# A change to a kernel

A Trainium2 kernel in Tile. Each change is traced through the code before it is run; then its result is given, and at the end why.

## The reference

~~~python
import math
import jax, jax.numpy as jnp
from jax import lax
import numpy as np
D_MODEL = 1024
BATCH = 1
SEQ = 1024
DEPTH = 1
HEAD_DIM = 64
MIX_WIDTH = D_MODEL
A_HEADS = (MIX_WIDTH // 2) // HEAD_DIM
A_KV_HEADS = 2
A_GROUP = A_HEADS // A_KV_HEADS
B_HEADS = (MIX_WIDTH // 2) // HEAD_DIM
WINDOW = 128
BLOCK = 128
D_FF = 4 * D_MODEL
EPS = 1e-6
A_Q_W = A_HEADS * HEAD_DIM
A_KV_W = A_KV_HEADS * HEAD_DIM
B_W = B_HEADS * HEAD_DIM
IN_SPLITS = tuple(np.cumsum([A_Q_W, A_KV_W, A_KV_W, B_W, B_W, B_W]).tolist())
IN_WIDTH = A_Q_W + 2 * A_KV_W + 3 * B_W + B_HEADS
kernel_name = "hybrid_swa_sinks_fox_sqrelu"
def rmsnorm(x, g):
    x32 = x.astype(jnp.float32)
    y = x32 * lax.rsqrt(jnp.mean(x32 * x32, axis=-1, keepdims=True) + EPS)
    return (y * g.astype(jnp.float32)).astype(x.dtype)
def alibi_slopes(n):
    return jnp.exp2(-(8.0 / n) * (jnp.arange(n, dtype=jnp.float32) + 1.0))
def swa_sinks_attention(q, k, v, sinks):
    b, s, _, d = q.shape
    nb = s // BLOCK
    scale = 1.0 / math.sqrt(d)
    qb = q.reshape(b, nb, BLOCK, A_KV_HEADS, A_GROUP, d)
    pad = ((0, 0), (BLOCK, 0), (0, 0), (0, 0))
    kp = jnp.pad(k, pad).reshape(b, nb + 1, BLOCK, A_KV_HEADS, d)
    vp = jnp.pad(v, pad).reshape(b, nb + 1, BLOCK, A_KV_HEADS, d)
    kb = jnp.concatenate([kp[:, :-1], kp[:, 1:]], axis=2)
    vb = jnp.concatenate([vp[:, :-1], vp[:, 1:]], axis=2)
    scores = jnp.einsum('bnqkgd,bnskd->bnkgqs', qb, kb).astype(jnp.float32) * scale
    qpos = BLOCK + jnp.arange(BLOCK)
    kpos = jnp.arange(2 * BLOCK)
    dist = qpos[:, None] - kpos[None, :]
    band = (dist >= 0) & (dist < WINDOW)
    first_pad = (jnp.arange(nb) == 0)[:, None, None] & (kpos < BLOCK)[None, None, :]
    valid = band[None] & ~first_pad
    slopes = alibi_slopes(A_HEADS).reshape(A_KV_HEADS, A_GROUP)
    alibi = -slopes[:, :, None, None] * dist.astype(jnp.float32)[None, None]
    scores = scores + alibi[None, None]
    scores = jnp.where(valid[None, :, None, None], scores, -jnp.inf)
    sink = sinks.astype(jnp.float32).reshape(1, 1, A_KV_HEADS, A_GROUP, 1, 1)
    m = jnp.maximum(jnp.max(scores, axis=-1, keepdims=True), sink)
    p = jnp.exp(scores - m)
    denom = jnp.sum(p, axis=-1, keepdims=True) + jnp.exp(sink - m)
    p = (p / denom).astype(v.dtype)
    out = jnp.einsum('bnkgqs,bnskd->bnqkgd', p, vb)
    return out.reshape(b, s, A_HEADS, d)
def forgetting_attention(q, k, v, log_f):
    b, s, h, d = q.shape
    nb = s // BLOCK
    scale = 1.0 / math.sqrt(d)
    c = jnp.cumsum(log_f, axis=1)
    c_keys = jnp.transpose(c, (0, 2, 1))
    qb = jnp.moveaxis(q.reshape(b, nb, BLOCK, h, d), 1, 0)
    cb = jnp.moveaxis(c.reshape(b, nb, BLOCK, h), 1, 0)
    kpos = jnp.arange(s)
    def block_step(args):
        qi, ci, i = args
        sc = jnp.einsum('bqhd,bshd->bhqs', qi, k).astype(jnp.float32) * scale
        bias = jnp.transpose(ci, (0, 2, 1))[..., None] - c_keys[:, :, None, :]
        qpos = i * BLOCK + jnp.arange(BLOCK)
        causal = kpos[None, :] <= qpos[:, None]
        sc = jnp.where(causal[None, None], sc + bias, -jnp.inf)
        p = jax.nn.softmax(sc, axis=-1).astype(v.dtype)
        return jnp.einsum('bhqs,bshd->bqhd', p, v)
    out = lax.map(block_step, (qb, cb, jnp.arange(nb)))
    return jnp.moveaxis(out, 0, 1).reshape(b, s, h, d)
def setup_inputs(seed: int = 0) -> dict:
    key = jax.random.key(seed)
    ks = jax.random.split(key, 14)
    f32 = jnp.float32
    x = jax.random.normal(ks[0], (BATCH, SEQ, D_MODEL), f32)
    attn_norm_g = 1.0 + 0.02 * jax.random.normal(ks[1], (D_MODEL,), f32)
    w_in = jax.random.normal(ks[2], (D_MODEL, IN_WIDTH), f32) * D_MODEL ** -0.5
    b_forget = 2.0 + 0.5 * jax.random.normal(ks[3], (B_HEADS,), f32)
    q_norm_a = 1.0 + 0.02 * jax.random.normal(ks[4], (HEAD_DIM,), f32)
    k_norm_a = 1.0 + 0.02 * jax.random.normal(ks[5], (HEAD_DIM,), f32)
    sink_logits = 0.5 * jax.random.normal(ks[6], (A_HEADS,), f32)
    q_norm_b = 1.0 + 0.02 * jax.random.normal(ks[7], (HEAD_DIM,), f32)
    k_norm_b = 1.0 + 0.02 * jax.random.normal(ks[8], (HEAD_DIM,), f32)
    w_out = jax.random.normal(ks[9], (MIX_WIDTH, D_MODEL), f32) * MIX_WIDTH ** -0.5
    mlp_norm_g = 1.0 + 0.02 * jax.random.normal(ks[10], (D_MODEL,), f32)
    w_up = jax.random.normal(ks[11], (D_MODEL, D_FF), f32) * D_MODEL ** -0.5
    w_down = jax.random.normal(ks[12], (D_FF, D_MODEL), f32) * D_FF ** -0.5
    return {"x": x, "attn_norm_g": attn_norm_g, "w_in": w_in, "b_forget": b_forget,
            "q_norm_a": q_norm_a, "k_norm_a": k_norm_a, "sink_logits": sink_logits,
            "q_norm_b": q_norm_b, "k_norm_b": k_norm_b, "w_out": w_out,
            "mlp_norm_g": mlp_norm_g, "w_up": w_up, "w_down": w_down}
def reference(x, attn_norm_g, w_in, b_forget, q_norm_a, k_norm_a, sink_logits,
              q_norm_b, k_norm_b, w_out, mlp_norm_g, w_up, w_down):
    b, s, _ = x.shape
    for _layer in range(DEPTH):
        xn = rmsnorm(x, attn_norm_g)
        proj = jnp.einsum('bsd,de->bse', xn, w_in)
        qa, ka, va, qb, kb, vb, f_logit = jnp.split(proj, IN_SPLITS, axis=-1)
        qa = rmsnorm(qa.reshape(b, s, A_HEADS, HEAD_DIM), q_norm_a)
        ka = rmsnorm(ka.reshape(b, s, A_KV_HEADS, HEAD_DIM), k_norm_a)
        va = va.reshape(b, s, A_KV_HEADS, HEAD_DIM)
        out_a = swa_sinks_attention(qa, ka, va, sink_logits)
        qb = rmsnorm(qb.reshape(b, s, B_HEADS, HEAD_DIM), q_norm_b)
        kb = rmsnorm(kb.reshape(b, s, B_HEADS, HEAD_DIM), k_norm_b)
        vb = vb.reshape(b, s, B_HEADS, HEAD_DIM)
        log_f = jax.nn.log_sigmoid(f_logit.astype(jnp.float32) + b_forget.astype(jnp.float32))
        out_b = forgetting_attention(qb, kb, vb, log_f)
        mixed = jnp.concatenate([out_a.reshape(b, s, A_Q_W), out_b.reshape(b, s, B_W)], axis=-1)
        x = x + jnp.einsum('bse,ed->bsd', mixed, w_out)
        hn = rmsnorm(x, mlp_norm_g)
        hid = jnp.square(jax.nn.relu(jnp.einsum('bsd,df->bsf', hn, w_up)))
        x = x + jnp.einsum('bsf,fd->bsd', hid, w_down)
    return x
_drawn_inputs = setup_inputs
def setup_inputs(seed=0):
    import zlib
    import numpy as np
    out = dict(_drawn_inputs(seed))
    spreads = {}
    factors = {'attn_norm_g': 4.898,
     'q_norm_a': 8.0,
     'k_norm_a': 8.0,
     'q_norm_b': 8.0,
     'k_norm_b': 8.0,
     'mlp_norm_g': 8.97,
     'sink_logits': 8.0}
    for name, (base, spread) in spreads.items():
        noise = np.random.default_rng([zlib.crc32(name.encode()), seed]).standard_normal(out[name].shape)
        drawn = base * np.exp(spread * noise) if base else spread * noise
        out[name] = __import__('jax').numpy.asarray(drawn.astype(out[name].dtype))
    for name, factor in factors.items():
        out[name] = (out[name] * factor).astype(out[name].dtype)
    return out
~~~

## The kernel

This version passes the check below. Parts that the changes do not touch are left out, as marked.

~~~python
import math
from contextlib import ExitStack, nullcontext
import concourse.bass as bass
import concourse.tile as tile
from concourse import mybir
from concourse._compat import with_exitstack
F32 = mybir.dt.float32
F32R = mybir.dt.float32r
BF16 = mybir.dt.bfloat16
AF = mybir.ActivationFunctionType
ALU = mybir.AluOpType
AX = mybir.AxisListType
PSUM = bass.MemoryType.PSUM
P = 128
D = 1024
S = 1024
KT = D // P
NT = S // P
HD = 64
NH = 8
FF = 4096
NF = FF // P
NJ = NF // 2
EPS = 1e-6
WN = 392
WL = 416
NW = 7
NWARM = 7
HPO = 8000
HPA = 5000
NU = 4
NS = 4
DEPTH = 2
LAST_CS = (slice(0, 256), slice(256, 512))
LAST = (6, 7, 0, 1, 2, 3, 4, 5)
ORDER_B = (0, 2, 1, 3)
ORDER_END = (1, 3, 0, 2)
PACE = (
# ... lines 39 to 44 left out
SPLITS = ((0, 4), (0, 7), (1, 1), (1, 4), (1, 6), (2, 5), (3, 3))
BIG = 1e30
@with_exitstack
def hybrid_layer(
    ctx: ExitStack,
    tc: tile.TileContext,
    xT: bass.AP,
    x: bass.AP,
    vecs: bass.AP,
    w_a0: bass.AP,
    w_a1: bass.AP,
    w_b: bass.AP,
    w_o: bass.AP,
    w_u: bass.AP,
    w_d: bass.AP,
    yT: bass.AP,
):
    nc = tc.nc
    def mm(out, lhsT, rhs, start, stop):
        return nc.tensor.matmul(out, lhsT, rhs, start=start, stop=stop)
    def split(hi, lo, src, hi_eng, lo_eng):
        if hi_eng is nc.scalar:
            hi_eng.copy(hi, src)
        else:
            hi_eng.tensor_copy(hi, src)
        return lo_eng.tensor_tensor(out=lo, in0=src, in1=hi.bitcast(F32), op=ALU.subtract)
    def rsqrt(pool, out, t, shape, tag):
        r0 = pool.tile(shape, F32, tag=tag + "r0", name="r0")
        u = pool.tile(shape, F32, tag=tag + "u", name="u")
        nc.scalar.activation(r0, t, AF.Ln)
        nc.scalar.activation(r0, r0, AF.Exp, scale=-0.5)
        nc.vector.tensor_tensor(out=u, in0=r0, in1=r0, op=ALU.mult)
        nc.vector.tensor_tensor(out=u, in0=u, in1=t, op=ALU.mult)
        nc.vector.tensor_scalar(
            out=u, in0=u, scalar1=-0.5, scalar2=1.5, op0=ALU.mult, op1=ALU.add
        )
        nc.vector.tensor_tensor(out=out, in0=r0, in1=u, op=ALU.mult)
    cp = ctx.enter_context(tc.tile_pool(name="cp", bufs=1))
    ident = cp.tile([P, P], F32, name="ident")
    nc.gpsimd.memset(ident, 0.0)
    nc.gpsimd.affine_select(
        out=ident, in_=ident, pattern=[[-1, P]], compare_op=ALU.not_equal,
        fill=1.0, base=0, channel_multiplier=1,
    )
    ones1 = cp.tile([P, 1], F32, name="ones1")
    nc.vector.memset(ones1, 1.0)
    vt = cp.tile([P, 68], F32, name="vt")
# ... lines 92 to 94 left out
    nsnk = cp.tile([P, NH], F32, name="nsnk")
    gqk = cp.tile([P, 2], F32, name="gqk")
    def small_vectors():
        nc.vector.tensor_scalar_mul(nsnk, snk, -1.0)
        for i in range(2):
            nc.vector.tensor_tensor(
                out=gqk[:, i : i + 1], in0=vec[:, 2 * i : 2 * i + 1],
                in1=vec[:, 2 * i + 1 : 2 * i + 2], op=ALU.mult,
            )
        nc.vector.tensor_scalar_mul(gqk, gqk, -0.25 / math.sqrt(HD))
    rstd = cp.tile([P, NT], F32, name="rstd")
    ep2 = cp.tile([P, NT], F32, name="ep2")
    rqk = cp.tile([P, NT, 6], F32, name="rqk")
# ... lines 108 to 114 left out
    nm_a, dn_a = (cp.tile([P, NH, NT], F32, name=name) for name in ("nm_a", "dn_a"))
    dn_b = [cp.tile([P, 2, NT], F32, name=f"dn_b{i}") for i in range(2)]
    o = {"zl": ctx.enter_context(
        tc.tile_pool(name="zl", bufs=1, side="left", reuse_waits="tile")
    )}
    def slot(tag, name, shape, dt=F32, pool=None):
        pool = o[pool or ("zx" if tag == "w6" else "zw" if tag[0] == "w" else "zl")]
        return pool.tile([P] + shape, dt, tag=tag, name=name, bufs=1)
    X = [
# ... lines 124 to 126 left out
    def x_part(j, k, rows):
        c, r0 = divmod(rows.start, 512)
        return X[c][k // 2][:, j, k % 2, r0 : r0 + rows.stop - rows.start]
    st_in = ExitStack()
    wp = st_in.enter_context(tc.tile_pool(name="wp", bufs=1, side="left"))
    at = ExitStack()
    ap1 = at.enter_context(tc.tile_pool(name="ap1", bufs=1, side="right"))
    ap2 = at.enter_context(tc.tile_pool(name="ap2", bufs=1, side="right"))
    ap3 = at.enter_context(tc.tile_pool(name="ap3", bufs=1, side="right"))
    qk_t = lambda name: ap1.tile([P, NT, 384], F32, tag="qk", name=name, bufs=2)
    def w_tiles(n):
        w = wp.tile([P, 2 * WL], F32R, tag="w", name="w", bufs=8)
        wr = wp.tile([P, WN], F32, tag="wr", name="wr", bufs=3)
        lo = 384 if n == 384 else 400
        return wr, w[:, :n], w[:, lo : lo + n]
    st0 = ExitStack()
    ps0 = st0.enter_context(tc.tile_pool(name="ps0", bufs=1, space=PSUM))
    qps = [ps0.tile([P, 512], F32, name=f"qps{t}") for t in range(NT)]
    warm = ap2.tile([P, 512], BF16, tag="u", name="warm", bufs=NU)
    nc.vector.memset(warm, 0.0)
    for _ in range(NWARM):
        mm(qps[7], warm[:, :P], warm, True, True)
    halves = [slice(c * 512, (c + 1) * 512) for c in range(2)]
    for k in range(KT):
        xr = ap2.tile([P, S], F32, tag="s", name="xr", bufs=NS)
        wr, wh, wl = w_tiles(384)
        ga = wr[:, 384:385]
        pieces = (slice(0, 256), slice(256, 512), halves[1]) if k == 0 else halves
        if k == 0:
            nc.sync.dma_start(wr[:, :385], w_a0[:, k, :])
        for i, cs in enumerate(pieces):
            eng = nc.scalar if k == 0 and i == 0 else nc.sync
            eng.dma_start(xr[:, cs], xT[k * P : (k + 1) * P, cs])
            if k and i == 0:
                nc.sync.dma_start(wr[:, :385], w_a0[:, k, :])
        if k == 0:
            nc.scalar.preload_act_table_set("natural_log_exp_and_others")
        if k == 2:
            nc.scalar.dma_start(vt[:, :28], vecs)
        split(wh, wl, wr[:, :384], nc.vector, nc.gpsimd if k else nc.vector)
        for cs in pieces:
            hi, lo = (x_part(j, k, cs) for j in range(2))
            nc.scalar.activation(hi, xr[:, cs], AF.Copy, scale=ga)
            last_x = nc.vector.scalar_tensor_tensor(
                out=lo, in0=xr[:, cs], scalar=ga,
                in1=hi.bitcast(F32), op0=ALU.mult, op1=ALU.subtract,
            )
        if k == 2:
            small_vectors()
        passes = ((0, wh), (0, wl), (1, wh))
        order = (
            [(t, j) for j in range(3) for t in range(NT)] if k == 0
            else [(t, j) for t in (range(NT) if k < KT - 1 else LAST) for j in range(3)]
        )
        for t, j in order:
            part_, w_ = passes[j]
            mm(
                qps[t][:, :384], x_part(part_, k, slice(t * P, (t + 1) * P)), w_,
                k == 0 and j == 0, k == KT - 1 and j == 2,
            )
    q0 = qk_t("q0")
    for t in LAST:
        eng = (nc.vector.tensor_copy, nc.scalar.copy)[t % 2]
        eng(q0[:, t, :], qps[t][:, :384])
    st0.close()
    psa = ExitStack()
    pa = psa.enter_context(tc.tile_pool(name="pa", bufs=1, space=PSUM, reuse_waits="tile"))
    psd = ExitStack()
    pd = psd.enter_context(tc.tile_pool(name="pd", bufs=2, space=PSUM, reuse_waits="tile"))
    copied, squared = [], []
    def load_w(src, n):
        his, los = [], []
        for k in range(KT):
            wr, wh, wl = w_tiles(n)
            nc.sync.dma_start(wr[:, :n], src[:, k, :])
            with ExitStack() as behind:
                for ins in (copied[-1], squared[-1]) if copied and k > 2 else ():
                    behind.enter_context(tc.issue_after(ins))
                behind.enter_context(tc.high_priority(offset=HPO))
                split(wh, wl, wr[:, :n], nc.scalar, nc.gpsimd)
            his.append(wh)
            los.append(wl)
        return his, los
    middle = []
    def proj(w, n, t):
        his, los = w
        ps = pd.tile([P, 512], F32, tag="pd", name="ps")
        tsl = slice(t * P, (t + 1) * P)
        for k in range(KT):
            hi, lo = (x_part(j, k, tsl) for j in range(2))
            mm(ps[:, :n], hi, his[k], k == 0, False)
            mm(ps[:, :n], hi, los[k], False, False)
            pe = mm(ps[:, :n], lo, his[k], False, k == KT - 1)
            if k == KT // 2:
                middle.append(pe.ins)
        return ps
    def qknorm(x, nh, tlo, thi, r=None):
        n = thi - tlo
        w = nh * HD
        ss, r0, u = (
            ap3.tile([P, 16], F32, tag=tag, name=tag, bufs=2)[:, : n * nh]
            for tag in ("ss", "sr0", "su")
        )
        m = n // 2
        for i in range(2):
            sq = ap2.tile([P, 512], F32, tag="sq", name="sq", bufs=1)[:, : m * w]
            xv = x[:, tlo + i * m : tlo + (i + 1) * m, :w]
            square = nc.gpsimd.tensor_tensor(
                out=sq.rearrange("p (t c) -> p t c", t=m), in0=xv, in1=xv, op=ALU.mult
            )
            if i == 0:
                squared.append(square.ins)
            nc.vector.tensor_reduce(
                out=ss[:, i * m * nh : (i + 1) * m * nh],
                in_=sq.rearrange("p (g d) -> p g d", d=HD), axis=AX.X, op=ALU.add,
            )
        th = lambda a: a.rearrange("p (t h) -> p t h", h=nh)
        nc.vector.scalar_tensor_tensor(
            out=th(ss), in0=th(ss), scalar=1.0 / HD,
            in1=ep2[:, tlo:thi].unsqueeze(2).to_broadcast([P, n, nh]),
            op0=ALU.mult, op1=ALU.add,
        )
        nc.scalar.activation(r0, ss, AF.Ln)
        nc.scalar.activation(r0, r0, AF.Exp, scale=-0.5)
        nc.vector.tensor_tensor(out=u, in0=r0, in1=r0, op=ALU.mult)
        nc.vector.tensor_tensor(out=u, in0=u, in1=ss, op=ALU.mult)
        na = nh + (2 if r is not None else 0)
        if r is None:
            rv = ap3.tile([P, 16], F32, tag="r", name="r", bufs=2)[:, : n * nh]
# ... lines 256 to 258 left out
        nc.vector.scalar_tensor_tensor(
            out=rv[:, :, :nh], in0=th(u), scalar=3.0, in1=th(r0),
            op0=ALU.subtract, op1=ALU.mult,
        )
        for t in range(n):
            xt = x[:, tlo + t, : na * HD].rearrange("p (h d) -> p h d", d=HD)
            nc.gpsimd.tensor_tensor(
                out=xt, in0=xt, in1=rv[:, t].unsqueeze(2).to_broadcast([P, na, HD]), op=ALU.mult
            )
    def split_v(src, name):
        v = ap1.tile([P, NT, P], F32R, tag="v", name=name, bufs=2)
        nc.vector.tensor_copy(v[:, :, :HD], src)
        nc.gpsimd.tensor_tensor(
            out=v[:, :, HD:], in0=src, in1=v[:, :, :HD].bitcast(F32), op=ALU.subtract
        )
        return v
    def q_split(hi, lo, src, gain):
        nc.scalar.activation(hi, src, AF.Copy, scale=gain)
        nc.vector.scalar_tensor_tensor(
            out=lo, in0=src, scalar=gain, in1=hi.bitcast(F32), op0=ALU.mult, op1=ALU.subtract
        )
    def turn(x, col, w, c, name):
        pt = pa.tile([P, 512], F32, tag="tr", name=name, bufs=3)
        for j in range(4):
            nc.tensor.transpose(
                pt[:w, j * P : (j + 1) * P], x[:, 4 * c + j, col : col + w], ident
            )
        return pt
    marks = []
    def paced():
        return tc.issue_after(marks[-1]) if marks else nullcontext()
    qa, va = {}, []
    rows_of = [slice(h * HD, (h + 1) * HD) for h in range(2)]
    def tiles_q_a(g, c):
        for j in range(2):
            qa[g, j, c] = ap2.tile([P, 2, 512], F32R, tag="q1", name=f"q1a{g}{j}", bufs=4)
    def make_q_a(g, c, j):
        x, col = (((q0, 0), (q3, 0)), ((q3, P), (q3, 2 * P)))[g][j]
        q1 = qa[g, j, c]
        pt = turn(x, col, P, c, "ptq")
        for h in range(2):
            r, ro = rows_of[h], rows_of[1 - h]
            q_split(q1[r, h, :], q1[ro, h, :], pt[r, :], gqk[r, 0:1])
    def make_q_b(x, p):
        q1 = [ap2.tile([P, S], F32R, tag="q1", name=f"q1b{p}{h}", bufs=4) for h in range(2)]
        for c in range(2):
            cs = slice(c * 512, (c + 1) * 512)
            pt = turn(x, 0, P, c, "ptq")
            for h in range(2):
                r, ro = rows_of[h], rows_of[1 - h]
                q_split(q1[h][r, cs], q1[h][ro, cs], pt[r, :], gqk[r, 1:2])
        return q1
    k2_of = [ap2.tile([P, S], F32R, name=f"k2z{i}") for i in range(2)]
    def k_split(k1, i, src, cs, both):
        r, ro = rows_of[i], rows_of[1 - i]
        nc.scalar.copy(k1[r, cs], src)
        nc.scalar.copy(k1[ro, cs], src)
        for rr in (r, ro) if both else (r,):
            nc.vector.tensor_tensor(
                out=k2_of[i][rr, cs], in0=src, in1=k1[r, cs].bitcast(F32), op=ALU.subtract
            )
    k1a = {}
    def make_k_a(x, col, c):
        cs = slice(c * 512, (c + 1) * 512)
        pt = turn(x, col, P, c, "ptk")
        for g in range(2):
            if c == 0:
                k1a[g] = ap2.tile([P, S], F32R, tag="k1", name=f"k1a{g}", bufs=2)
            k_split(k1a[g], g, pt[rows_of[g], :], cs, True)
    def make_k_b(x, col, p, h):
        k1 = ap2.tile([P, S], F32R, tag="k1", name=f"k1b{p}{h}", bufs=2)
        if p == 0:
            nc.gpsimd.memset(k2_of[h][rows_of[1 - h], :].bitcast(F32), 0.0)
        for c in range(2):
            cs = slice(c * 512, (c + 1) * 512)
            pt = turn(x, col + h * HD, HD, c, "ptk")
            k_split(k1, h, pt[:HD, :], cs, False)
        return k1
    def evict_pt(pt, cols):
        hi = ap2.tile([P, 512], F32R, tag="pth", name="pth", bufs=3)
        lo = ap2.tile([P, 512], F32R, tag="ptl", name="ptl", bufs=3)
        nc.scalar.copy(hi[:, cols], pt[:, cols])
        nc.vector.tensor_tensor(
            out=lo[:, cols], in0=pt[:, cols], in1=hi[:, cols].bitcast(F32), op=ALU.subtract
        )
        return hi, lo
    wa1 = load_w(w_a1, 392)
    rt = cp.tile([P, NT], F32, name="rt")
    for t in range(NT):
        xq = ap2.tile([P, S], F32, tag="s", name="xq", bufs=NS)
        nc.sync.dma_start(xq, x[t * P : (t + 1) * P, :])
        nc.scalar.activation(xq, xq, AF.Square, accum_out=rt[:, t : t + 1])
    nc.vector.tensor_scalar(
        out=rt, in0=rt, scalar1=1.0 / D, scalar2=EPS, op0=ALU.mult, op1=ALU.add
    )
    rsqrt(cp, rstd, rt, [P, NT], "rx")
    nc.vector.tensor_scalar_mul(ep2, rt, EPS)
    nc.vector.tensor_copy(rqk[:, :, 4:], rstd.unsqueeze(2).to_broadcast([P, NT, 2]))
    q3 = qk_t("q3")
    z = ap2.tile([P, NH, NT], F32, tag="zes", name="z", bufs=1)
    for t in range(0, NT, 4):
        qknorm(q0, 4, t, t + 4, rqk)
    ab = [ap2.tile([P, 4, 256], F32, tag="bias", name=f"ab{g}", bufs=2) for g in range(2)]
    dist = ap2.tile([P, 256], F32, tag="mt", name="dist", bufs=2)
    nc.gpsimd.iota(
        dist, pattern=[[-1, 256]], base=P, channel_multiplier=1,
        allow_small_or_imprecise_dtypes=True,
    )
    nc.gpsimd.affine_select(
        out=dist, in_=dist, pattern=[[-1, 256]], compare_op=ALU.is_ge, fill=BIG,
        base=P, channel_multiplier=1,
    )
    nc.gpsimd.affine_select(
        out=dist, in_=dist, pattern=[[1, 256]], compare_op=ALU.is_ge, fill=BIG,
        base=-1, channel_multiplier=-1,
    )
    with tc.issue_after(last_x.ins):
        for h in range(NH):
            nc.vector.tensor_scalar_mul(ab[h // 4][:, h % 4, :], dist, 2.0 ** -(h + 1))
    before = cp.tile([NH * NT, NH, NT], F32, name="before")
    nc.gpsimd.memset(before, 1.0)
    for pattern, base, sign in (
        ([[NT, NH], [1, NT]], -1, -1),
        ([[-NT, NH], [0, NT]], 0, 1),
        ([[NT, NH], [0, NT]], NT - 1, -1),
    ):
        nc.gpsimd.affine_select(
            out=before, in_=before, pattern=pattern, compare_op=ALU.is_ge, fill=0.0,
            base=base, channel_multiplier=sign,
        )
    def wa1_tile(t):
        with paced():
            ps = proj(wa1, 392, t)
        with tc.high_priority(offset=HPA):
            copied.append(nc.scalar.copy(q3[:, t, :], ps[:, :384]).ins)
            nc.scalar.activation(
                z[:, :, t], ps[:, 384:392], AF.Copy, scale=rstd[:, t : t + 1]
            )
            if t % 2:
                qknorm(q3, 6, t - 1, t + 1)
    def forget_gates():
# ... lines 400 to 403 left out
        zt = ap2.tile([P, 4, NT * NH], F32, tag="sq", name="zt", bufs=1)
        ze, zs, zp = zt[:, 0], zt[:, 1], zt[:, 2]
        nc.vector.scalar_tensor_tensor(out=ze, in0=zf, scalar=-1.0, in1=zf, op0=ALU.mult, op1=ALU.min)
        nc.scalar.activation(ze, ze, AF.Exp)
        nc.vector.tensor_scalar(out=zs, in0=ze, scalar1=2.0, scalar2=None, op0=ALU.add)
        nc.vector.reciprocal(zs, zs)
        nc.vector.tensor_tensor(out=zs, in0=zs, in1=ze, op=ALU.mult)
        nc.vector.tensor_tensor(out=ze, in0=zs, in1=zs, op=ALU.mult)
        nc.vector.tensor_scalar_mul(zp, ze, 2.0 / 17.0)
        for n in (15, 13, 11, 9, 7, 5, 3):
            nc.vector.scalar_tensor_tensor(
                out=zp, in0=zp, scalar=2.0 / n, in1=ze, op0=ALU.add, op1=ALU.mult
            )
        nc.vector.scalar_tensor_tensor(out=zp, in0=zp, scalar=2.0, in1=zs, op0=ALU.add, op1=ALU.mult)
        nc.vector.scalar_tensor_tensor(
            out=zt[:, 3], in0=zf, scalar=0.0, in1=zp,
            op0=ALU.min, op1=ALU.subtract,
        )
        pt = pa.tile([P, 512], F32, tag="tr", name="ptf", bufs=3)
        nc.tensor.transpose(pt[: NH * NT, :P], zt[:, 3], ident)
        cum = ap2.tile([P, 256], F32, tag="mt", name="cum", bufs=2)[: NH * NT, :P]
        nc.vector.tensor_tensor_scan(
            out=cum, data0=ones1[: NH * NT].to_broadcast([NH * NT, P]),
            data1=pt[: NH * NT, :P], initial=0.0, op0=ALU.mult, op1=ALU.add,
        )
        off = pa.tile([P, 512], F32, tag="tr", name="off", bufs=3)
# ... lines 430 to 433 left out
        offs = ap3.tile([NH * NT, 1], F32, name="offs")
# ... lines 435 to 437 left out
        )
        nc.sync.dma_start(c_d.rearrange("h (t q) -> (h t) q", q=P), cum)
    def start_a():
        for c in range(2):
            tiles_q_a(0, c)
        for t in range(2):
            wa1_tile(t)
        for c in range(2):
            wa1_tile(2 + c)
            with tc.issue_after(middle[-1]):
                prep(make_k_a, q0, P, c)
            prep(make_q_a, 0, c, 0)
        for g in range(2):
            va.append(split_v(q0[:, :, 256 + g * HD : 256 + (g + 1) * HD], f"va{g}"))
        prep(make_q_a, 0, 0, 1)
        for t in range(4, NT):
            wa1_tile(t)
        prep(make_q_a, 0, 1, 1)
    def scores_a(g, i):
        lo = 0 if i else P
        kr = slice(max(i - 1, 0) * P, max(i - 1, 0) * P + 256)
        pts = [
            ap2.tile([P, 2, 256], F32, tag=("u", "s")[j], name=f"sa{j}", bufs=(NU, NS)[j])
            for j in range(2)
        ]
        nm, dn = (a[:, 4 * g : 4 * g + 4, i] for a in (nm_a, dn_a))
        for h in range(2):
            sp = pa.tile([P, 2, 256], F32, tag="sc", name="sp", bufs=2)
            for j in range(2):
                qs = qa[g, j, i // 4][:, h, (i % 4) * P : (i % 4 + 1) * P]
                mm(sp[:, j, :], qs, k1a[g][:, kr], True, False)
                pe = mm(sp[:, j, :], qs, k2_of[g][:, kr], False, True)
            for j in range(2):
                hh = 2 * j + h
                n = 256 - lo
                nc.vector.tensor_tensor_reduce(
                    out=pts[j][:, h, lo:], in0=sp[:, j, :n], in1=ab[g][:, hh, lo:],
                    scale=1.0, scalar=nsnk[:, 4 * g + hh : 4 * g + hh + 1],
                    op0=ALU.add, op1=ALU.min, accum_out=nm[:, hh : hh + 1],
                )
        for hh in range(4):
            pr = pts[hh // 2][:, hh % 2, lo:]
            nc.scalar.activation(
                pr, pr, AF.Exp, scale=-1.0, bias=nm[:, hh : hh + 1],
                accum_out=dn[:, hh : hh + 1],
            )
        marks.append(pe.ins)
        return pts
    def mix_a(pts, g, i):
        pv = pa.tile([P, 512], F32, tag="pv", name="pv", bufs=1)
        kbs = ([i - 1] if i else []) + [i]
        for n, kb in enumerate(kbs):
            tp = pa.tile([P, 512], F32, tag="tr", name="tpa", bufs=3)
            c0 = (kb - i + 1) * P
            for hh in range(4):
                nc.tensor.transpose(
                    tp[:, hh * P : (hh + 1) * P], pts[hh // 2][:, hh % 2, c0 : c0 + P], ident
                )
            hi, lo_ = evict_pt(tp, slice(0, 512))
            mm(pv, va[g][:, kb, :], hi, n == 0, False)
            mm(pv, va[g][:, kb, :], lo_, False, n == len(kbs) - 1)
        tmp = ap2.tile([P, 512], F32, tag="mixr", name="tmp", bufs=2)[:HD]
        nc.scalar.copy(tmp, pv[HD:, :])
        mt = ap2.tile([P, 2, P], F32, tag="mt", name="mta", bufs=2)
        hv = lambda a: a.rearrange("p (j h q) -> p h j q", j=2, h=2)
        for h in range(2):
            nc.vector.tensor_tensor(
# ... lines 505 to 509 left out
    def inverse_to(first, dn, n):
        pt = pa.tile([P, 512], F32, tag="tr", name="ptn", bufs=3)
        nc.tensor.transpose(pt[: n * NT, :P], dn.rearrange("p h t -> p (h t)"), ident)
        rd = ap2.tile([P, 256], F32, tag="mt", name="rd", bufs=2)[: NH * NT, :P]
        nc.vector.reciprocal(rd[: n * NT], pt[: n * NT, :P])
        nc.sync.dma_start(
            rd_d[first : first + n].rearrange("h (t q) -> (h t) q", q=P), rd[: n * NT]
        )
    def inverse_a():
        es = ap2.tile([P, NH, NT], F32, tag="zes", name="es", bufs=1)
        nc.vector.tensor_tensor(
            out=es, in0=nm_a, in1=snk.unsqueeze(2).to_broadcast([P, NH, NT]), op=ALU.add
        )
        nc.scalar.activation(es, es, AF.Exp)
        nc.vector.tensor_tensor(out=dn_a, in0=dn_a, in1=es, op=ALU.add)
        inverse_to(0, dn_a, NH)
    def split_mix(e):
        got = {}
        def load():
            for c in range(2):
                cs = slice(c * 512, (c + 1) * 512)
                m, q = got[c] = [
                    ap2.tile([P, 512], dt, tag=n, name=n, bufs=2)
                    for n, dt in (("mixr", F32), ("mixn", F32R))
                ]
                nc.sync.dma_start(m, mix_d[e][:, cs])
                for h in range(2):
                    nc.sync.dma_start(
                        q[rows_of[h], :].bitcast(F32), rd_d[2 * e + h, cs].partition_broadcast(HD)
                    )
        def make(c):
            m, q = got[c]
            lo = ap2.tile([P, 512], F32R, tag="mixs", name="mixs", bufs=1)
            with tc.issue_after(mixed[-1]):
                nc.vector.tensor_tensor(out=m, in0=m, in1=q.bitcast(F32), op=ALU.mult)
            split(q, lo, m, nc.scalar, nc.gpsimd)
            for part_, t in enumerate((q, lo)):
                nc.sync.dma_start(
                    mixs_d[e][part_][:, c * 512 : (c + 1) * 512], t.bitcast(F32)
                )
        return [load, lambda: make(0), lambda: make(1)]
    mixed = []
    def project_b(p):
        got = {}
        def tile_t(t):
            if t == 0:
                got["w"] = load_w(w_b[p], 384)
                qkb[p] = qk_t(f"qkb{p}")
            qk = qkb[p]
            with paced():
                ps = proj(got["w"], 384, t)
            with tc.high_priority(offset=HPO):
                copied.append(nc.scalar.copy(qk[:, t, :], ps[:, :384]).ins)
            if t % 4 == 3:
                with tc.high_priority(offset=HPA):
                    qknorm(qk, 4, t - 3, t + 1, rqk)
        return [lambda t=t: tile_t(t) for t in range(NT)]
    heads = {}
    def prep_q(p):
        heads[p, "q"] = make_q_b(qkb[p], p)
    def prep_k(p, h):
        heads[p, "k1", h] = make_k_b(qkb[p], P, p, h)
        if h == 0:
            load_c(p, 0)
    def load_c(p, h):
        cb = heads[p, "cb", h] = ap2.tile([P, S], F32, tag="bias", name=f"cb{p}{h}", bufs=2)
        nc.sync.dma_start(cb, c_d[2 * p + h].partition_broadcast(P))
    def prep_v(p, h):
        c0 = 256 + h * HD
        heads[p, "v", h] = split_v(qkb[p][:, :, c0 : c0 + HD], f"vb{p}{h}")
    def scores_b(p, qp, h):
        q1, k1, k2, cb = heads[p, "q"][h], heads[p, "k1", h], k2_of[h], heads[p, "cb", h]
        probs = []
        for i in (2 * qp, 2 * qp + 1):
            nk = (i + 1) * P
            pr = ap2.tile(
# ... lines 586 to 588 left out
            nm = ap3.tile([P, 4], F32, tag="nm", name="nmb", bufs=4)
            dn = ap3.tile([P, 4], F32, tag="dn", name="dnb", bufs=4)
            qs = q1[:, i * P : (i + 1) * P]
            for c in range((nk + 511) // 512):
# ... lines 593 to 595 left out
                sp = pa.tile([P, 512], F32, tag="sc", name="spb", bufs=2)
# ... lines 597 to 599 left out
                if (c + 1) * 512 >= nk:
                    cm = ap2.tile([P, 512], F32, tag="cm", name="cm", bufs=1)[:, :n]
# ... lines 602 to 629 left out
    def mix_b(probs, p, qp, h):
        r = slice(h * HD, (h + 1) * HD)
        if not pv_b:
            pv_b.append(pa.tile([P, 512], F32, tag="pv", name="pvb", bufs=1))
        half = (len(mixed) % 2) * 256
        pv = pv_b[0][:, half : half + 256]
        for b in range(qp + 1):
            tp = pa.tile([P, 512], F32, tag="tr", name="tpb", bufs=3)
# ... lines 638 to 657 left out
        mt = ap2.tile([P, 256], F32, tag="mt", name="mtb", bufs=2)
# ... lines 659 to 661 left out
        )
        mixed.append(add.ins)
        ms = slice(qp * 256, (qp + 1) * 256)
        if p < 3:
            nc.sync.dma_start(mix_d[4 + p, r, ms], mt[r, :])
        else:
            last_mix.append(split(mh[7][r, ms], ml[7][r, ms], mt[r, :], nc.scalar, nc.vector))
    qkb = {}
    ended = []
    mh, ml, mixt, last_mix = {}, {}, {}, []
    pend = []
    def prep(f, *a):
        with tc.high_priority(offset=HPA):
            return f(*a)
    def drain(n):
        while len(pend) > n:
            prep(pend.pop(0))
    def unit(score, mix):
        got = prep(score)
        pend.append(lambda: mix(got))
        drain(DEPTH)
    fillers = []
    def fill(rest=False):
        while fillers and (rest or fillers[0][0] <= len(marks)):
            fillers.pop(0)[1]()
    def ahead(p, u):
        if p > 3:
            return
        if u == 4:
            prep(prep_q, p)
        if u == 5:
            prep(prep_k, p, 0)
        if u == 6:
            prep(prep_v, p, 0)
        if u == 7:
            prep(prep_k, p, 1)
    def heads_a(g):
        for i in range(NT):
            unit(lambda: scores_a(g, i), lambda got, i=i: mix_a(got, g, i))
            if g:
                ahead(0, i)
            if (g, i) == (0, 5):
                forget_gates()
            if (g, i) in ((0, 4), (1, 0)):
                tiles_q_a(1, g)
                for j in range(2):
                    prep(make_q_a, 1, g, j)
            fill()
    splitting = []
    def heads_b(p):
        for u in range(8):
            qp, h = (ORDER_END if p == 3 and u > 3 else ORDER_B)[u % 4], u // 4
            unit(lambda: scores_b(p, qp, h), lambda got, qp=qp, h=h: mix_b(got, p, qp, h))
            if u == 1:
                load_c(p, 1)
            if u == DEPTH:
                prep(prep_v, p, 1)
                if p:
                    prep(inverse_to, 6 + 2 * p, dn_b[(p - 1) % 2], 2)
                else:
                    prep(inverse_a)
            for step in [st.pop(0) for st in splitting if st]:
                step()
            if (p, u) in SPLITS:
                splitting.append(split_mix(SPLITS.index((p, u))))
                splitting[-1].pop(0)()
            if (p, u) == (3, 1):
                load_mix(5)
            ahead(p + 1, u)
            fill()
    pda = ExitStack()
    def out_start():
        st_in.close()
        psd.close()
        o["zw"] = ctx.enter_context(
            tc.tile_pool(name="zw", bufs=1, side="left", reuse_waits="tile")
        )
        o["pm0"] = pda.enter_context(
            tc.tile_pool(name="pm0", bufs=1, space=PSUM, reuse_waits="tile")
        )
        mix_tiles(7)
        load_mix(3)
    MIX = {7: "m0", 0: "m1", 1: "m2", 2: "m3", 3: "r1", 4: "r0", 5: "m4", 6: "m1"}
    def mix_tiles(e):
        m = mixt[e] = slot(MIX[e], f"mix{e}", [2, S], F32R)
        mh[e], ml[e] = m[:, 0, :], m[:, 1, :]
    def load_mix(e):
        mix_tiles(e)
        return nc.sync.dma_start(mixt[e].bitcast(F32), mixs_d[e].rearrange("c p s -> p c s"))
    WOS = ("w5", "w0", "w6", "w1", "w5", "w0", "w6")
    nout = [0]
    def out_weights(dt, e0):
        i = nout[0] = nout[0] + 1
        wr = o["zw"].tile([P, 4, P], F32, tag="wor", name="wor", bufs=2)
        nc.sync.dma_start(wr, w_o[dt][:, e0 : e0 + 4, :])
        w = slot(WOS[i - 10] if i > 9 else f"w{i % 2}", "wos", [2, 4, P], F32R)
        split(w[:, 0], w[:, 1], wr, nc.scalar, nc.gpsimd)
        return w[:, 0], w[:, 1]
    first = []
    def first_weights():
        nout[0] += 1
        wr = ap2.tile([P, 4, P], F32, tag="mixr", name="wor", bufs=2)
        nc.sync.dma_start(wr, w_o[0][:, 0:4, :])
        w = slot("m4", "wos", [2, 4, P], F32R)
        split(w[:, 0], w[:, 1], wr, nc.scalar, nc.gpsimd)
        first.append((w[:, 0], w[:, 1]))
    def out_products(ps, w, es):
        wh, wl = w
        for e in es:
            j = e % 4
            for c in range(2):
                cs = slice(c * 512, (c + 1) * 512)
                mm(ps[c], wh[:, j, :], mh[e][:, cs], j == 0, False)
                mm(ps[c], wh[:, j, :], ml[e][:, cs], False, False)
            for c in range(2):
                cs = slice(c * 512, (c + 1) * 512)
                mm(ps[c], wl[:, j, :], mh[e][:, cs], False, j == 3)
    def first_banks():
        return [o["pm0"].tile([P, 512], F32, tag=f"m{c}", name=f"po{c}") for c in range(2)]
    def out_first(dt):
        xt = slot(f"w{2 + dt % 2}", "xt", [S])
        ld = nc.sync.dma_start(xt, xT[dt * P : (dt + 1) * P, :])
        w = out_weights(dt, 0) if dt else first.pop()
        if dt == 2:
            with tc.issue_after(ld.ins):
                load_mix(4)
        ps = first_banks()
        with paced():
            out_products(ps, w, range(4))
        t = slot("w4", "pc", [S])
        for c in range(2):
            cs = slice(c * 512, (c + 1) * 512)
            nc.scalar.copy(t[:, cs], ps[c])
            nc.gpsimd.tensor_tensor(out=xt[:, cs], in0=xt[:, cs], in1=t[:, cs], op=ALU.add)
        nc.sync.dma_start(part_d[dt], xt)
    for p in range(4):
        for t, f in enumerate(project_b(p)):
            fillers.append((PACE[8 * p + t], f))
            if p == 3 and t == 5:
                fillers += [(0, first_weights), (0, lambda: load_mix(0))]
            if p == 3 and t == 6:
                fillers += [(0, lambda: load_mix(1)), (0, lambda: load_mix(2))]
    fillers.append((0, out_start))
    fillers += [(PACE[32 + dt], lambda dt=dt: out_first(dt)) for dt in range(KT)]
    start_a()
    heads_a(0)
    heads_a(1)
    for p in range(4):
        heads_b(p)
    fill(True)
    mix6 = load_mix(6)
    ahead_of = []
    for dt in (0, 4):
        ps = first_banks() if dt == 0 else [
            pa.tile([P, 512], F32, tag="sc", name=f"po{c}", bufs=2) for c in range(2)
        ]
        ahead_of.append((dt, ps, out_weights(dt, 4)))
    def beside(n, mark, *es):
        _, ps, w = ahead_of[n]
        with tc.issue_after(mark):
            out_products(ps, w, es)
    beside(0, marks[-1], 4, 5)
# ... lines 824 to 829 left out
    for dt, ps, w in ahead_of:
        out_products(ps, w, [7])
    at.close()
    o["zx"] = ctx.enter_context(
        tc.tile_pool(name="zx", bufs=1, side="left", reuse_waits="tile")
    )
    o["zr"] = ctx.enter_context(
        tc.tile_pool(name="zr", bufs=1, side="right", reuse_waits="tile")
    )
    UP = (1, 2, 3, 6, 7, 5, 4)
# ... lines 840 to 843 left out
    rr = o["zr"].tile([P, S], F32, name="rr")
    left, right = slice(0, 512), slice(512, 1024)
    part = {}
    def h_split(n, t, src, gain):
        hi, lo = bh[n][:, t, :], bl[n][:, t, :]
        part["cast"] = nc.scalar.activation(hi, src, AF.Copy, scale=gain)
        nc.vector.scalar_tensor_tensor(
            out=lo, in0=src, scalar=gain, in1=hi.bitcast(F32), op0=ALU.mult, op1=ALU.subtract
        )
    def out_finish(dt, ps):
        t, gain = dt % 4, gm[:, dt : dt + 1]
        h = slot(f"w{2 + dt // 4}", "h", [S]) if dt < 7 else rr
        with tc.issue_after(part["load"].ins) if dt == 7 else nullcontext():
            part["load"] = nc.sync.dma_start(h, part_d[dt])
        for c, cs in enumerate((left, right)):
            nc.vector.tensor_tensor(out=h[:, cs], in0=ps[c], in1=h[:, cs], op=ALU.add)
        nc.sync.dma_start(h_d[dt], h)
        if dt < 4:
            h_split(1, t, h[:, left], gain)
            ts = part["t"] = slot("r1", "ts", [4, 512])
            b12 = part["b12"] = slot("w4", "b12", [512])
            part["cast"] = nc.scalar.activation(b12, h[:, right], AF.Copy, scale=gain)
            nc.vector.scalar_tensor_tensor(
                out=ts[:, 0], in0=h[:, left], scalar=gain, in1=b12, op0=ALU.mult, op1=ALU.subtract
            )
            return
# ... lines 870 to 876 left out
        ):
            nc.vector.scalar_tensor_tensor(
                out=ts[:, i], in0=h[:, q], scalar=gain, in1=other, op0=ALU.mult, op1=op
            )
        part["rest"] = lambda: sum_splits(ts, t, ((0, 5), (3, 4)))
        sum_splits(ts, t, ((1, 6), (2, 7)))
        if t < 3:
            part.pop("rest")()
    def sum_splits(ts, t, which):
        for i, n in which:
            split(bh[n][:, t], bl[n][:, t], ts[:, i], nc.scalar, nc.vector)
    raws, up_loads, up_sums = {}, {}, {}
    def up_load(j):
        raws[j] = slot({0: "m3", 1: "m2"}.get(j, f"r{j % 2}"), "wur", [2, KT, P])
        for i in range(2):
            up_loads[j] = nc.sync.dma_start(raws[j][:, i], w_u[j + i * NJ])
    def minus(out, a, b, eng=nc.vector):
        eng.tensor_tensor(out=out, in0=a, in1=b, op=ALU.subtract)
    def plus(out, a, b, eng=nc.vector):
        eng.tensor_tensor(out=out, in0=a, in1=b, op=ALU.add)
    def up_sum(j):
        raw = raws.pop(j)
        s = slot("m5" if j % 2 == 0 else "m4" if j > 1 else "r1", "wus", [4, 4, P])
        a11, a12, a21, a22 = raw[:, 0, :4], raw[:, 0, 4:], raw[:, 1, :4], raw[:, 1, 4:]
        plus(s[:, 0], a21, a22)
        minus(s[:, 1], s[:, 0], a11)
        minus(s[:, 2], a11, a21)
        minus(s[:, 3], a12, s[:, 1])
        return {1: a11, 2: a12, 3: s[:, 3], 4: a22, 5: s[:, 0], 6: s[:, 1], 7: s[:, 2]}
    nw = [0]
    def w_slot(name, shape, dt=F32):
        nw[0] += 1
        return slot(f"w{(1, 5, 0, 6, 3, 4, 2)[(nw[0] - 1) % NW]}", name, shape, dt)
    def up_weights(n, src):
        w = w_slot("wu", [2, 4, P], F32R)
        split(w[:, 0], w[:, 1], src, nc.scalar, nc.vector if n in (2, 6, 5) else nc.gpsimd)
        return w
    with tc.issue_after(mix6.ins):
        up_load(0)
    for dt, ps, w in ahead_of:
        out_finish(dt, ps)
    with tc.issue_after(last_mix[-1].ins):
        up_sums[0] = up_sum(0)
    pda.close()
    psa.close()
    pm = ctx.enter_context(tc.tile_pool(name="pm", bufs=1, space=PSUM, reuse_waits="tile"))
    nbank = [0]
    def bank(name):
        nbank[0] += 1
        return pm.tile([P, 512], F32, tag=f"m{nbank[0] % 8}", name=name, bufs=1)
    casts = []
    for dt in (1, 5, 2, 6, 3, 7):
# ... lines 929 to 932 left out
        if dt == 5:
            with tc.issue_after(part["load"].ins):
                up_load(1)
        casts.append(part["cast"].ins)
        if dt == 3:
            up_ahead = [up_weights(1, up_sums[0][1]), up_weights(1, raws[1][:, 0, :4])]
    def up_products(n, w, ps):
        for k in range(4):
            mm(ps, w[:, 0, k], bh[n][:, k], k == 0, False)
            mm(ps, w[:, 0, k], bl[n][:, k], False, False)
            mm(ps, w[:, 1, k], bh[n][:, k], False, k == 3)
# ... lines 944 to 947 left out
        src = up_sums.pop(0) if j == 0 else up_sum(j)
# ... lines 949 to 981 left out
    def up_end(j, b):
        nc.scalar.activation(b, b, AF.Relu)
        nc.scalar.activation(b, b, AF.Square)
        t = slot("m3", "ht", [4, 512])
        b11, b21, b22, b12 = (b[:, i] for i in range(4))
        minus(t[:, 0], b11, b12)
        plus(t[:, 1], b22, t[:, 0])
        minus(t[:, 2], b22, b12)
        minus(t[:, 3], b21, t[:, 1])
        nc.sync.dma_start(hid_d[0:3, j].rearrange("n p c -> p n c"), b[:, :3])
        nc.sync.dma_start(hid_d[3:7, j].rearrange("n p c -> p n c"), t)
    HID = {1: 0, 2: 1, 3: 2, 5: 3, 6: 4, 7: 5, 4: 6}
    tmp = lambda name, n: o["zr"].tile([P, n], F32, tag="tmp", name=name, bufs=1)
    def square_of(dt):
        for cs in (left, right):
            t = rr[:, cs] if dt == 0 else tmp("sq", 512)
            with tc.issue_after(up_loads[dt + 2].ins):
                nc.sync.dma_start(t, h_d[dt][:, cs])
            nc.scalar.activation(t, t, AF.Square)
            if dt:
                plus(rr[:, cs], rr[:, cs], t)
    def mean_square():
        ones = tmp("ones", P)
        nc.vector.memset(ones, 1.0)
        for c in range(2):
            cs = slice(c * 512, (c + 1) * 512)
            pr = bank("pms")
            mm(pr, ones, rr[:, cs], True, True)
            nc.vector.tensor_scalar(
                out=rr[:, cs], in0=pr, scalar1=1.0 / D, scalar2=EPS, op0=ALU.mult, op1=ALU.add
            )
            nc.vector.reciprocal(rr[:, cs], rr[:, cs])
    G = 4
    NG = NJ // G
    PHASES = (
# ... lines 1017 to 1021 left out
    STEPS = [(f, g) for f in range(len(PHASES)) for g in range(NG)]
    SETS = (("r0", "m0"), ("r1", "m4"), ("m1", "m2"))
    FIRST = (("r0", "m0"), ("c10", "c11"), ("r1", "m4"), ("c12", "c13"))
    NC = 10
# ... lines 1026 to 1028 left out
    def queue(out, in_):
        with tc.issue_after(queued[-1].ins) if queued else nullcontext():
            queued.append(nc.sync.dma_start(out, in_))
    def down_slots(i):
        for name in PHASES[STEPS[i][0]][1]:
            blocks[i, name] = slot(f"c{ncs[0] % NC}", "wd" + name, [G, 512], F32, "zr")
            ncs[0] += 1
    def down_load(i, name, js):
        n, m = int(name[1]) - 1, int(name[2]) - 1
        r0 = (STEPS[i][1] * G + m * NJ) * P
        queue(
            blocks[i, name][:, js],
            w_d[r0 + js.start * P : r0 + js.stop * P, n * 512 : (n + 1) * 512].rearrange(
                "(j p) d -> p j d", p=P
            ),
        )
    def down_set():
        i = nset[0]
        nset[0] += 1
        return [
            slot(tag, name, [2, 2, 512], F32R, "zr" if tag[0] == "c" else None)
            for tag, name in zip(FIRST[i] if i < len(FIRST) else SETS[i % 3], ("hx", "wx"))
        ]
# ... lines 1052 to 1106 left out
    def sum_of(name, i):
        t = sums[name] = slot(f"c{NC + i}", name, [4, 512], F32, "zr")
        return t
    def h_add(c, dt, cs):
        nset[1] += 1
        h = slot(*(("m3", "hy", [4, 512]), ("m5", "hy", [4, 512]))[nset[1] % 2])
        nc.sync.dma_start(h, h_d[dt : dt + 4, :, cs].rearrange("t p s -> p t s"))
        r = rr[:, cs].unsqueeze(1).to_broadcast([P, 2, 512])
        for d in (slice(0, 2), slice(2, 4)):
            nc.vector.tensor_tensor(out=c[:, d], in0=c[:, d], in1=r, op=ALU.mult)
            plus(c[:, d], c[:, d], h[:, d])
    def h_sum(c, dt, cs):
        h_add(c, dt, cs)
        nc.sync.dma_start(
            yT[dt * P : (dt + 4) * P, cs].rearrange("(t p) s -> p t s", p=P), c
        )
# ... lines 1123 to 1169 left out
_INS = ["xT", "x", "vecs", "w_a0", "w_a1", "w_b", "w_o", "w_u", "w_d"]
# ... lines 1171 to 1202 left out
def kernel(**inputs):
# ... lines 1204 to 1211 left out
    for name in _INS:
        a = laid[name]
        arrays[f"in_{name}_dram"] = a
        args.append(
            nc.dram_tensor(f"in_{name}_dram", a.shape, mybir.dt.from_np(a.dtype), kind="ExternalInput").ap()
        )
    args.append(nc.dram_tensor("out_0_dram", (D, S), F32, kind="ExternalOutput").ap())
# ... lines 1219 to 1224 left out
~~~

## The check

Each version is built for the chip and then run in the instruction-level simulator with its race detector on. The run must end, and the outputs must be finite and agree with the reference within bounds. A version can fail by a data race, a semaphore race, a deadlock, NaN or inf, wrong values, a read of memory that it has not written, or a refusal by the build. The simulator fills memory that was never written with NaN and refuses most reads of bytes that still belong to an earlier tile. Tile gives a tile its slot at its first write; tiles of one tag take their slots in the order in which the code first writes them, while other ready work may be reordered; a deadlock over slots is found when the kernel is built.

## Change 1, to the kernel above

~~~diff
--- before.py
+++ after.py
@@ -62,11 +62,10 @@
     nc = tc.nc
     def mm(out, lhsT, rhs, start, stop):
         return nc.tensor.matmul(out, lhsT, rhs, start=start, stop=stop)
+    split_casts = []
     def split(hi, lo, src, hi_eng, lo_eng):
-        if hi_eng is nc.scalar:
-            hi_eng.copy(hi, src)
-        else:
-            hi_eng.tensor_copy(hi, src)
+        cast = (hi_eng.copy if hi_eng is nc.scalar else hi_eng.tensor_copy)(hi, src)
+        split_casts[:] = [cast.ins]
         return lo_eng.tensor_tensor(out=lo, in0=src, in1=hi.bitcast(F32), op=ALU.subtract)
     def rsqrt(pool, out, t, shape, tag):
         r0 = pool.tile(shape, F32, tag=tag + "r0", name="r0")
@@ -184,16 +183,7 @@
                 qps[t][:, :384], x_part(part_, k, slice(t * P, (t + 1) * P)), w_,
                 k == 0 and j == 0, k == KT - 1 and j == 2,
             )
-    q0 = qk_t("q0")
-    for t in LAST:
-        eng = (nc.vector.tensor_copy, nc.scalar.copy)[t % 2]
-        eng(q0[:, t, :], qps[t][:, :384])
-    st0.close()
-    psa = ExitStack()
-    pa = psa.enter_context(tc.tile_pool(name="pa", bufs=1, space=PSUM, reuse_waits="tile"))
-    psd = ExitStack()
-    pd = psd.enter_context(tc.tile_pool(name="pd", bufs=2, space=PSUM, reuse_waits="tile"))
-    copied, squared = [], []
+    copied, squared, split_of = [], [], []
     def load_w(src, n):
         his, los = [], []
         for k in range(KT):
@@ -203,10 +193,23 @@
                 for ins in (copied[-1], squared[-1]) if copied and k > 2 else ():
                     behind.enter_context(tc.issue_after(ins))
                 behind.enter_context(tc.high_priority(offset=HPO))
-                split(wh, wl, wr[:, :n], nc.scalar, nc.gpsimd)
+                low = split(wh, wl, wr[:, :n], nc.scalar, nc.gpsimd)
+            split_of[:] = [split_casts[0], low.ins]
             his.append(wh)
             los.append(wl)
         return his, los
+    wa1 = load_w(w_a1, 392)
+    last_a1 = list(split_of)
+    q0 = qk_t("q0")
+    for t in LAST:
+        eng = (nc.vector.tensor_copy, nc.scalar.copy)[t % 2]
+        with tc.issue_after(last_a1[0]) if t in (1, 3, 5) else nullcontext():
+            eng(q0[:, t, :], qps[t][:, :384])
+    st0.close()
+    psa = ExitStack()
+    pa = psa.enter_context(tc.tile_pool(name="pa", bufs=1, space=PSUM, reuse_waits="tile"))
+    psd = ExitStack()
+    pd = psd.enter_context(tc.tile_pool(name="pd", bufs=2, space=PSUM, reuse_waits="tile"))
     middle = []
     def proj(w, n, t):
         his, los = w
@@ -231,9 +234,10 @@
         for i in range(2):
             sq = ap2.tile([P, 512], F32, tag="sq", name="sq", bufs=1)[:, : m * w]
             xv = x[:, tlo + i * m : tlo + (i + 1) * m, :w]
-            square = nc.gpsimd.tensor_tensor(
-                out=sq.rearrange("p (t c) -> p t c", t=m), in0=xv, in1=xv, op=ALU.mult
-            )
+            with tc.issue_after(last_a1[1]) if not squared else nullcontext():
+                square = nc.gpsimd.tensor_tensor(
+                    out=sq.rearrange("p (t c) -> p t c", t=m), in0=xv, in1=xv, op=ALU.mult
+                )
             if i == 0:
                 squared.append(square.ins)
             nc.vector.tensor_reduce(
@@ -342,7 +346,6 @@
             out=lo[:, cols], in0=pt[:, cols], in1=hi[:, cols].bitcast(F32), op=ALU.subtract
         )
         return hi, lo
-    wa1 = load_w(w_a1, 392)
     rt = cp.tile([P, NT], F32, name="rt")
     for t in range(NT):
         xq = ap2.tile([P, S], F32, tag="s", name="xq", bufs=NS)
@@ -450,9 +453,8 @@
         for g in range(2):
             va.append(split_v(q0[:, :, 256 + g * HD : 256 + (g + 1) * HD], f"va{g}"))
         prep(make_q_a, 0, 0, 1)
-        for t in range(4, NT):
+        for t in range(4, NT - 1):
             wa1_tile(t)
-        prep(make_q_a, 0, 1, 1)
     def scores_a(g, i):
         lo = 0 if i else P
         kr = slice(max(i - 1, 0) * P, max(i - 1, 0) * P + 256)
@@ -794,6 +796,7 @@
             nc.scalar.copy(t[:, cs], ps[c])
             nc.gpsimd.tensor_tensor(out=xt[:, cs], in0=xt[:, cs], in1=t[:, cs], op=ALU.add)
         nc.sync.dma_start(part_d[dt], xt)
+    fillers += [(1, lambda: wa1_tile(NT - 1)), (1, lambda: prep(make_q_a, 0, 1, 1))]
     for p in range(4):
         for t, f in enumerate(project_b(p)):
             fillers.append((PACE[8 * p + t], f))
~~~

### Trace

1. The hunks, in the diff's order.
 - `split` now keeps its cast in `split_casts` and returns the same subtract.
 - `q0`, its evictions from `qps`, `st0.close()`, `pa` and `pd` move below `load_w`. A list `split_of` is added.
 - `load_w` records the cast and subtract of its last split. `wa1 = load_w(w_a1, 392)` now runs before the `q0` evictions, and the copies with t in (1, 3, 5) get an `issue_after`.
 - The first square of `qknorm` gets an `issue_after` on the last low half.
 - The old `wa1` line is removed.
 - `start_a` runs tiles 4..6 and drops `make_q_a(0, 1, 1)`.
 - Two fillers with threshold 1 carry tile 7 and that `make_q_a`, ahead of `project_b`.

2. New names.
 `(hi_eng.copy if hi_eng is nc.scalar else hi_eng.tensor_copy)(hi, src)` makes the same calls as before, with the same operands. `.ins` on such a result is already used, in `copied.append(nc.scalar.copy(...).ins)`. Inside `load_w`, `split_casts[0]` is read straight after its own `split`, so it is the k = 7 cast in the final trip. `last_a1 = list(split_of)` is a copy, so the `load_w` calls of `project_b` cannot change it. `copied` and `squared` exist before `load_w` runs. Both are empty there, so `if copied and k > 2` adds no edges, as before, when no `wa1_tile` had run either. `qknorm` is first called after `last_a1` is set.

3. Can the earlier `load_w` clash over slots?
 Tag "w" has 8 buffers. Phase 0 takes tiles k = 0..7 and `wa1` takes the next 8. The k = 7 tile of `wa1` at worst waits for the last product of phase 0, which is t = 5, j = 2 in `LAST`. Tag "wr" has 3 buffers, and `wa1` k = 7 needs the splits of k = 4 done. None of these reads `q0` or waits for an eviction of `qps`. The relative order of first writes in both tags is unchanged, because nothing between the old place and the new one uses them. The sync DMA order is unchanged too, since the moved evictions hold no DMA. No space is added.

4. Is `issue_after(last_a1[0])` on three copies a cycle?
 The marked instruction is the ScalarE cast of `wa1` k = 7. For odd t the engine tuple picks `nc.scalar.copy`, so t = 1, 3, 5 are on the cast's own engine. The cast needs its DMA, a free "wr" slot and a free "w" slot. The slot's release comes from matmuls into `qps`, all of which are traced earlier and need no eviction: each of the 8 `qps` tiles has its own bank through all k. So the edge points from an instruction that never needs the copies. The copies finish later, and the new `pa` and `pd` tiles over those banks wait for them through the pool's dependencies; `load_w` uses neither pool. `st0.close()` still follows all eight evictions.

5. The square's edge.
 `with tc.issue_after(last_a1[1]) if not squared` covers the call i = 0 of `qknorm(q0, 4, 0, 4, rqk)` only; `squared` is non-empty afterwards. Both instructions are on GpSimd. The low half depends on its cast, and the cast on nothing of `q0`. Data hazards keep their own tracking, as the edge only adds order. Closed by the absence of any `q0` operand in `load_w`.

6. When does tile 7 run?
 In `heads_a(0)`, i = 0: `unit` calls `scores_a(0, 0)`, which appends one mark. `drain(2)` leaves the one pending mix. `fill()` sees thresholds 1 <= 1, so it runs `wa1_tile(7)` and then `make_q_a(0, 1, 1)`. `PACE` is left out, but its entries stand behind these two in the list, so `w_b[0]` cannot be loaded in code order before the last read of `wa1`.

7. Does anything read the results of tile 7 sooner?
 The readers are q3[:, 7], z[:, :, 7] and qa[0, 1, 1].
 - Units 0..3 use `qa[g, j, i // 4]` with i // 4 = 0: qa[0, 0, 0] and qa[0, 1, 0], both made in `start_a`. The latter reads q3 tiles 0..3, written by then.
 - qa[0, 1, 1] is first read in unit i = 4, after the filler of unit 0.
 - `make_q_a(1, g, j)` for c = 0 reads q3 tiles 0..3 at (0, 4), and for c = 1 tiles 4..7 at (1, 0).
 - `forget_gates()` comes at (0, 5). Its reading of `z` is partly left out, but tile 7 is written in code order five units earlier.
 - `k1a` and `va` come from `q0` alone.
 - `qknorm(q3, 6, 6, 8)` runs in tile 7 and normalises both tile 6 and tile 7. Tile 6 has no reader before then: the only candidate, `make_q_a(0, 1, 1)`, is behind it in the list.

8. Could the delay close a wait cycle?
 `wa1_tile(7)` runs under `paced()`, so its products follow the last product of `scores_a(0, 0)`. That unit takes two "sc" tiles, both first uses, and tags "u" and "s" with 4 buffers each. It needs neither "pd" nor "tr". The "pd" tile of tile 7 needs the two ScalarE evictions of tile 5, which do not depend on the mark.
 The ptq tile of `make_q_a(0, 1, 1)` can take a "tr" slot early, because its first transposes read q3 tile 4. It then holds that slot until q3 tile 7 is ready. The chain behind it is tile 7's normalisation, proj(7), mark 0, then qa[0, 1, 0] and k1a, whose "tr" tiles come earlier in code. Nothing in that chain wants a later "tr" tile. The mixes do, and they only wait.
 Tag "q1" keeps its first-write order: (j0, c0), (j0, c1), (j1, c0), (j1, c1), then group 1 from (0, 4).

9. Weight slots of `project_b(0)`.
 Its casts for k <= 2 wait for the release of `wa1` tiles, now after proj(7). For k > 2 they follow `copied[-1]`, and the low halves on GpSimd follow `squared[-1]`; both now belong to tile 7 at the time of loading and are already traced. proj(7) needs no part of `w_b`, so the wait has one direction. Tag "qk" has 2 buffers. `qkb0` waits for `q0`, whose last readers (make_k_a, make_q_a with j = 0, split_v) are all in `start_a`.
 Tags "sq" (1 buffer), "ss", "sr0", "su" (2 each): the tiles of the delayed `qknorm` come before `zt` at (0, 5) and before those of `qkb0` in code. Each is consumed by its own chain.

10. PSUM content.
 proj(7) starts with `k == 0` and stops at k = 7 in its own "pd" bank. Scores interleaved on TensorE use "sc" banks. A start in one bank clears written-bits in that bank alone, as the Trainium skill states in "PSUM — Partial Sum Buffer", so the partial sum survives. Every value is computed from the same operands as before.

11. Weighing.
 No step ended in a fault. The riskiest new access is unit 4's read of qa[0, 1, 1], closed by the filler `(1, lambda: prep(make_q_a, 0, 1, 1))` that `fill()` runs after unit 0. The residual risk is a slot or order cycle found by the scheduler around the held "tr" tile or the new edges; the printed dependencies show none. The forecast is that this version passes.

Verdict before the run: it passes the check (chance of passing: 88 in 100).

### Result

The version passed the check. It also gave the right result on a Trainium2 chip.

## Why change 1 passed

A near version produced NaN or inf:

~~~text
NonfiniteError: ptq_889 has 8192 nan elements, 25%
~~~

From that version to this one:

~~~diff
--- before.py
+++ after.py
@@ -456,5 +456,4 @@
         for t in range(4, NT - 1):
             wa1_tile(t)
-        prep(make_q_a, 0, 1, 1)
     def scores_a(g, i):
         lo = 0 if i else P
@@ -798,5 +797,5 @@
             nc.gpsimd.tensor_tensor(out=xt[:, cs], in0=xt[:, cs], in1=t[:, cs], op=ALU.add)
         nc.sync.dma_start(part_d[dt], xt)
-    fillers.append((1, lambda: wa1_tile(NT - 1)))
+    fillers += [(1, lambda: wa1_tile(NT - 1)), (1, lambda: prep(make_q_a, 0, 1, 1))]
     for p in range(4):
         for t, f in enumerate(project_b(p)):
~~~

The easiest place to break is `make_q_a(0, 1, 1)`. With g = 0 and j = 1 it picks `(q3, 0)`, and with c = 1 `turn` transposes `x[:, 4 * c + j, ...]`, that is q3 tiles 4 to 7. Tile 7 of `q3` is written only by `wa1_tile(NT - 1)`, now a filler run after unit 0. Tile dependencies follow code order, so the reader must be traced after that writer. The rule comes from the code and the check's treatment of unwritten memory.

The passing line is `fillers += [(1, lambda: wa1_tile(NT - 1)), (1, lambda: prep(make_q_a, 0, 1, 1))]`. `fill()` pops from the front, so tile 7 is evicted and `qknorm(q3, 6, 6, 8)` is traced before the transposes. The qa[0, 1, 1] it makes is first read in unit i = 4.

The near version left `prep(make_q_a, 0, 1, 1)` at the end of `start_a`, after tiles 4 to 6 only. Its fourth transpose took unwritten bytes. The message fits exactly: one read of `pt[r, :]` covers 64 x 512 = 32768 elements, and the block of tile 7 is 64 x 128 = 8192, or 25%.

The trace in hindsight. The forecast was right. Steps 6 and 7 decided it: the fillers run tile 7 first, and "the only candidate, `make_q_a(0, 1, 1)`, is behind it in the list". Step 11 named unit 4's read of qa[0, 1, 1] as the riskiest; the near run puts the break one link earlier, at the read of q3 tile 7. Step 6 on `PACE` and step 7 on `forget_gates` touched left-out lines and said so or used only list and code position. The pass settles step 8's doubt about the held "tr" tile and the residual doubt about an order cycle from the new edges: the build found none, and the chip run ended with the right result.

To carry over. When the producer of one tile of a buffer is deferred into a queue of later work, list every reader of that tile index, including transposes that span several tiles, and check that each is traced after the producer.
